# A change to a kernel

A Trainium2 kernel in Tile. Each change is traced through the code before it is run; then its result is given, and at the end why.

## The inputs

From the reference program:

~~~python
D_MODEL = 1024
BATCH = 1
SEQ = 512
DEPTH = 1
D_RNN = 1024
RNN_BLOCKS = 4
RNN_BW = D_RNN // RNN_BLOCKS
CONV_W = 4
LRU_C = 8.0
ATT_GROUPS = ((128, 1), (512, 4), (2048, 16))
N_GROUPS = len(ATT_GROUPS)
ATT_HEADS = 8
ATT_HEAD_DIM = 64
ATT_W = ATT_HEADS * ATT_HEAD_DIM
ATT_BLOCK = 128
OFF_XR = 0
OFF_YR = OFF_XR + D_RNN
OFF_Q = OFF_YR + D_RNN
OFF_K = OFF_Q + N_GROUPS * ATT_W
OFF_V = OFF_K + N_GROUPS * ATT_W
OFF_GA = OFF_V + N_GROUPS * ATT_W
OFF_GB = OFF_GA + D_MODEL
N_IN = OFF_GB + D_MODEL
N_EXPERTS = 32
TOP_K = 4
D_FF = D_MODEL
SWIGLU_ALPHA = 1.702
SWIGLU_LIMIT = 7.0
MOE_BLOCK = 128
PLE_DIM = 256
ALPHA = (2.0 * DEPTH) ** 0.25
BETA = (8.0 * DEPTH) ** -0.25
LN_EPS = 1e-5
kernel_name = 'hybrid_rglru_dilated_attn_moe_deepnorm'
_first_inputs = setup_inputs
_narrow_inputs = setup_inputs
~~~

The reference program's inputs, by name, type and shape:

~~~text
x: float32 [1, 512, 1024]
p: float32 [1, 1, 512, 256]
w_in: float32 [1, 1024, 8704]
conv_w: float32 [1, 4, 1024]
conv_b: float32 [1, 1024]
w_rg: float32 [1, 4, 256, 256]
b_rg: float32 [1, 1024]
w_ig: float32 [1, 4, 256, 256]
b_ig: float32 [1, 1024]
lru_lambda: float32 [1, 1024]
w_rnn_out: float32 [1, 1024, 1024]
w_att_out: float32 [1, 512, 1024]
w_out: float32 [1, 1024, 1024]
ln1_g: float32 [1, 1024]
ln1_b: float32 [1, 1024]
w_router: float32 [1, 1024, 32]
b_router: float32 [1, 32]
w_gate: float32 [1, 32, 1024, 1024]
b_gate: float32 [1, 32, 1024]
w_up: float32 [1, 32, 1024, 1024]
b_up: float32 [1, 32, 1024]
w_down: float32 [1, 32, 1024, 1024]
b_down: float32 [1, 32, 1024]
ln2_g: float32 [1, 1024]
ln2_b: float32 [1, 1024]
w_ple: float32 [1, 256, 1024]
w_ple_gate: float32 [1, 1024, 1024]
b_ple_gate: float32 [1, 1024]
ln3_g: float32 [1, 1024]
ln3_b: float32 [1, 1024]
~~~

## The kernel

This version passes the check below. Parts that the changes do not touch are left out, as marked.

~~~python
import math
from collections import deque
from contextlib import ExitStack
import concourse.bass as bass
import concourse.tile as tile
from concourse import mybir
from concourse.masks import make_identity
F32 = mybir.dt.float32
F32R = mybir.dt.float32r
BF16 = mybir.dt.bfloat16
I32 = mybir.dt.int32
U32 = mybir.dt.uint32
AF = mybir.ActivationFunctionType
OP = mybir.AluOpType
AX = mybir.AxisListType
PSUM = bass.MemoryType.PSUM
S = 512
D = 1024
KT = D // 128
R = 4
HEADS = 8
NG = 3
AW = 512
OFF_XR, OFF_YR, OFF_Q, OFF_K, OFF_V, OFF_GA, OFF_GB = 0, 1024, 2048, 3584, 5120, 6656, 7680
# ... lines 25 to 31 stand in the diff
class InOrder:
    def __init__(self, tc, engine):
        self.tc, self.engine, self.on = tc, engine, False
    def __getattr__(self, name):
        method = getattr(self.engine, name)
        def call(*args, **kw):
            ins = method(*args, **kw)
            return self.tc.keep_in_program_order(ins) if self.on else ins
        return call
class TwoBanks:
    def __init__(self, tiles):
        self.tiles = tiles
    def __getitem__(self, key):
        return self.tiles[key[1].start // 512]
def build(tc, a, out):
    nc = tc.nc
    V, A, T = [InOrder(tc, engine) for engine in (nc.vector, nc.scalar, nc.tensor)]
    G = nc.gpsimd
    w_in = a["w_in"][0]
    def hi_lo(hi, lo, src):
        A.activation(hi, src, AF.Copy)
        V.tensor_tensor(lo, src, hi.bitcast(F32), op=OP.subtract)
    def mm3(ps, lhs, rhs, first, last):
        T.matmul(ps, lhs[0], rhs[0], start=first, stop=False)
        T.matmul(ps, lhs[0], rhs[1], start=False, stop=False)
        T.matmul(ps, lhs[1], rhs[0], start=False, stop=last)
    stacks = []
    def stack():
        stacks.append(ExitStack())
        return stacks[-1]
    top = stack()
    const = top.enter_context(tc.tile_pool(name="const", bufs=1))
# ... lines 64 to 71 stand in the diff
    def w_load(parts, kt=KT):
        n = sum(p.shape[1] for p in parts)
        raw = wp.tile([128, kt, n], F32, name="wraw", bufs=2)
        c = 0
        for p in parts:
            m = p.shape[1]
            nc.sync.dma_start(raw[:, :, c:c + m], p.rearrange("(k p) n -> p k n", p=128))
            c += m
        return raw
    def w_split(raw, into=None):
        _, kt, n = raw.shape
        if into is None:
            into = [wp.tile([128, kt, n], F32R, name=name) for name in ("whi", "wlo")]
        hi, lo = into
        for k in range(0, kt, 4):
            c = slice(k, min(k + 4, kt))
            hi_lo(hi[:, c], lo[:, c], raw[:, c])
        return hi, lo
    def w_unit(parts, kt=KT, into=None):
        return w_split(w_load(parts, kt), into)
    def run_units(units):
        ws = [w_unit(*units[0][:2])]
        for n, (_, _, use) in enumerate(units):
            if n + 1 < len(units):
                ws.append(w_unit(*units[n + 1][:2]))
            use(ws[n])
    bgu = const.tile([128, D], F32R, name="bgu")
# ... lines 99 to 101 left out
    xth = xtp.tile([128, KT, S], F32R, name="xth")
    xtl = xtp.tile([128, KT, S], F32R, name="xtl")
    x_v = a["x"][0].rearrange("(r i) d -> i r d", r=R)
    out_v = out[0].rearrange("(r i) d -> i r d", r=R)
    def project(ps, w, m, ks=range(KT)):
        c = slice(m * 128, m * 128 + 128)
        for k in ks:
            mm3(ps, (w[0][:, k, c], w[1][:, k, c]), (xth[:, k], xtl[:, k]), k == 0, k == KT - 1)
# ... lines 110 to 115 left out
    ot = [o_tile(p) for p in range(4)]
    att = stack()
    ap_ = att.enter_context(tc.tile_pool(name="att", bufs=2))
    mk = att.enter_context(tc.tile_pool(name="mask", bufs=1))
    dr = att.enter_context(tc.tile_pool(name="attd", bufs=2, space=bass.MemoryType.DRAM))
    ps_p = att.enter_context(tc.tile_pool(name="psp", bufs=2, space=PSUM))
# ... lines 122 to 129 stand in the diff
        di = mt.tile([128, 256], I32, name="di")
        G.iota(di, pattern=[[-1, 256]], base=128, channel_multiplier=1)
        df = mt.tile([128, 256], F32, name="df")
        V.tensor_copy(df, di)
        d4 = mt.tile([128, 128], I32, name="d4")
        V.tensor_scalar(d4, di[:, 128:], 3, None, op0=OP.bitwise_and)
# ... lines 136 to 138 left out
        V.tensor_scalar(t0, df, 0.0, None, op0=OP.is_ge)
        V.tensor_scalar(mask12[:, 0], t0[:, 128:], 1.0, -NEG, op0=OP.subtract, op1=OP.mult)
        V.scalar_tensor_tensor(d4f, d4f, 0.0, t0[:, 128:], op0=OP.is_equal, op1=OP.mult)
        V.tensor_scalar(mask12[:, 1], d4f, 1.0, -NEG, op0=OP.subtract, op1=OP.mult)
        V.scalar_tensor_tensor(t0, df, 128.0, t0, op0=OP.is_le, op1=OP.mult)
        V.tensor_scalar(mask0, t0, 1.0, -NEG, op0=OP.subtract, op1=OP.mult)
# ... lines 145 to 148 left out
    def qkv_items(p, st):
        def cols(off, g, n=128):
            return w_in[:, off + g * AW + p * 128: off + g * AW + p * 128 + n]
        def to_q(g, ps):
            A.activation(st["q"][:, g], ps, AF.Copy)
        def to_k(g, ps):
            A.activation(st["k"][0:64, g, 0], ps[0:64], AF.Copy)
            V.tensor_copy(st["k"][64:128, g, 1], ps[64:128])
        def qk_item(n, ps=None):
            if n == 0:
                st["q"] = ap_.tile([128, NG, S], F32, name="q")
                st["k"] = ap_.tile([128, NG, 2, S], F32, name="k")
                G.memset(st["k"][64:128, :, 0], 0.0)
                G.memset(st["k"][0:64, :, 1], 0.0)
            todo = [(OFF_Q, 0, to_q), (OFF_Q, 1, to_q), (OFF_Q, 2, to_q),
                    (OFF_K, 0, to_k), (OFF_K, 1, to_k), (OFF_K, 2, to_k)]
            if ps is None:
# ... lines 166 to 168 left out
                project(ps, st["w"], n % (st["w"][0].shape[2] // 128))
            todo[n][2](todo[n][1], ps)
        def v_item(n, first):
            key = "v0" if first else "v12"
            if n == 0:
                st["w"] = w_unit([cols(OFF_V, 0, 256)] if first else [cols(OFF_V, 1), cols(OFF_V, 2)])
                st[key] = ap_.tile([128, R, 256], F32, name=key)
# ... lines 176 to 182 left out
        its = [lambda ps=None, n=n: qk_item(n, ps) for n in range(6)] + [lambda n=n: v_item(n, False) for n in (0, 2)]
# ... lines 184 to 195 left out
    def att_a(p, n, st):
# ... lines 197 to 200 left out
        lo = 0 if n else 128
# ... lines 202 to 211 left out
        for side, (s, mask, c) in enumerate(((s0, mask0, lo), (s12, mask12.rearrange("p a b -> p (a b)"), 0))):
# ... lines 213 to 217 left out
            for h in range(2):
                A.activation(m[:, h, c:], m[:, h, c:], AF.Exp, bias=nm[:, side, h:h + 1], scale=0.125,
                             accum_out=stat[:, side, n, 2 + h:3 + h])
# ... lines 221 to 230 left out
    def att_b(n, sm):
        pts = []
        for side in range(2):
            bs = range(2) if n or side else (1,)
            tp = ps_t.tile([128, 2, 2, 128], F32, name="pt")
# ... lines 236 to 238 left out
            pt = ap_.tile([128, 2, 2, 128], F32, name=f"pt{side}")
# ... lines 240 to 258 left out
    def att_d(p, st):
        own, other = st["st"], st["other"]
# ... lines 261 to 266 left out
        A.activation(e, e, AF.Exp, scale=0.125)
# ... lines 268 to 273 left out
        V.tensor_tensor(u, u, z[:, :, :, :, None].to_broadcast([128, 2, R, 2, 64]), op=OP.mult)
        oT = ps_o.tile([128, S], F32, name="oT")
        for side in range(2):
            for n in range(R):
                T.matmul(oT[:, (cls if side else blk)(n)], u[:, side, n].rearrange("p h d -> p (h d)"), ident,
                         start=side == 0 and n == 0, stop=side == 1 and n == R - 1)
        A.activation(ot[p], oT, AF.Copy)
    sts = [dict() for _ in range(4)]
    its = qkv_items(0, sts[0])
    for engine in (V, A, T):
        engine.on = True
    x4, raw = [], []
    for q in range(4):
        x4.append(gh_tile(q).rearrange("p a b -> p (a b)").rearrange("p (r c) -> p r c", r=R))
        nc.sync.dma_start(x4[q], x_v[:, :, q * 256:q * 256 + 256])
        if q == 0:
            raw.append(w_load([w_in[:, OFF_Q:OFF_Q + 128]]))
    raw.append(w_load([w_in[:, OFF_Q + AW:OFF_Q + AW + 128]]))
    for q in range(4):
        for kk in range(2):
            k = 2 * q + kk
            tp = ps_t.tile([128, S], F32, name="pt")
            for r in range(R):
                T.transpose(tp[:, r * 128:(r + 1) * 128], x4[q][:, r, kk * 128:kk * 128 + 128], ident)
            hi_lo(xth[:, k], xtl[:, k], tp)
        if q == 0:
            w = w_split(raw[0])
# ... lines 301 to 303 left out
    project(ps, w, 0, (KT - 2, KT - 1))
    gh = [gh_tile(n) for n in range(4)]
    sts[0]["w"] = w_split(raw[1])
    its[0](ps)
    for engine in (V, A, T):
        engine.on = False
    for it in its[1:]:
# ... lines 311 to 319 stand in the diff
            for _ in range(2):
                if fill:
                    fill.popleft()()
            if prev:
                att_c(*prev)
            pts = att_b(n, sm)
# ... lines 326 to 337 left out
    gates = [[mg_tile(j, c) for c in range(KT)] for j in range(2)]
    mgh, mgl = [None] * KT, [None] * KT
# ... lines 340 to 342 left out
    ghh = fp.tile([128, KT, S], F32R, name="ghh", bufs=1)
# ... lines 344 to 346 left out
    ps_g = mid_ps.enter_context(tc.tile_pool(name="psg", bufs=4, space=PSUM))
# ... lines 348 to 352 left out
    for n, name in enumerate(("conv_b", "b_rg", "b_ig", "lru_lambda")):
        nc.sync.dma_start(pr[32 + 8 * n:40 + 8 * n], a[name][0].rearrange("(c p) -> c p", p=128))
    tp = ps_g.tile([128, 64], F32, name="pg")
    T.transpose(tp, pr, ident[:64, :64])
    par = r1.tile([128, 8, 8], F32, name="par")
    V.tensor_copy(par.rearrange("p j c -> p (j c)"), tp)
# ... lines 359 to 391 left out
    def rnn_out(n, w):
# ... lines 393 to 396 left out
                ps = ps_g.tile([128, S], F32, name="pg")
# ... lines 398 to 400 left out
        V.tensor_tensor(g, g, xc[n], op=OP.mult)
# ... lines 402 to 404 left out
        A.activation(r, r, AF.Exp, scale=-2.0)
        A.activation(q, q, AF.Sqrt)
        V.scalar_tensor_tensor(q, r, 1.0, q, op0=OP.add, op1=OP.mult)
        V.tensor_tensor(q, q, g, op=OP.mult)
        for m in range(2):
            V.tensor_tensor_scan(q[:, m], r[:, m], q[:, m], 0.0, OP.mult, OP.add)
        V.tensor_tensor(q, gh[n], q, op=OP.mult)
        lo = gh_tile(n, F32R)
        hi_lo(ghh[:, 2 * n:2 * n + 2], lo, q)
        ghl.extend(lo[:, m] for m in range(2))
        if n == 0:
            for p in range(4):
                lo = (r if p < 2 else g)[:, p % 2]
# ... lines 418 to 459 left out
    def branch(w, u, src, g, after):
        kt = len(src[1])
        for m in range(2):
            c = slice(m * 128, m * 128 + 128)
            ps = ps_p.tile([128, S], F32, name="pp")
            for k in range(kt):
                mm3(ps, (w[0][:, k, c], w[1][:, k, c]), (src[0][:, k], src[1][k]), k == 0, k == kt - 1)
            V.tensor_tensor(g[2 * u + m], g[2 * u + m], ps, op=OP.mult)
            after(2 * u + m)
    def merge(c):
        g = fp.tile([128, S], F32, name="g")
        V.tensor_tensor(g, gates[0][c], gates[1][c], op=OP.add)
        mgh[c], mgl[c] = [mg_tile(j, c, F32R) for j in range(2)]
        hi_lo(mgh[c], mgl[c], g)
    units = []
    for u in range(4):
        units.append((cols(a["w_att_out"][0], u), 4, lambda w, u=u: branch(
            w, u, (oth, otl), gates[1], lambda c: None)))
    for u in range(4):
        units.append((cols(a["w_rnn_out"][0], u), KT, lambda w, u=u: branch(w, u, (ghh, ghl), gates[0], merge)))
# ... lines 480 to 484 left out
    ring = stack()
    w3 = ring.enter_context(tc.tile_pool(name="w3", bufs=1))
    wr_p = ring.enter_context(tc.tile_pool(name="ring", bufs=2))
    mo = stack()
    mp = mo.enter_context(tc.tile_pool(name="moe1", bufs=1))
    slots = {"wraw": (wp, 2), "ring": (wr_p, 4), "ringb": (wr_p, 2)}
    order = deque(["ring"] * 4 + ["ring2"] * 2 + ["wraw"] * 2 + ["ringb"] * 2)
    w_n = [0]
    def w_pair(shape):
        w_n[0] += 1
        pool = w3 if w_n[0] % 3 == 0 else wp
        return [pool.tile(shape, F32R, name=name) for name in ("whi", "wlo")]
    def slot(tag, shape, dt=F32):
        pool, m = slots[tag]
        return pool.tile(shape, dt, name=tag, tag=tag, bufs=m)
# ... lines 500 to 517 stand in the diff
    rt = x1_st.enter_context(tc.tile_pool(name="rt", bufs=2))
    acc = mp.tile([128, R, D], F32, name="acc")
    x1 = acc
    epst = mp.tile([128, 1], F32, name="epst")
    V.memset(epst, EPS)
    ps_r = ps_g
    def bcast(ap, shape):
        return ap.to_broadcast(shape)
    def row(src):
        return src.rearrange("(o d) -> o d", o=1)
    def norm(pool, x, st, g, b):
# ... lines 529 to 531 left out
        A.activation(rs, mv[:, 1:2], AF.Sqrt, bias=epst)
        V.scalar_tensor_tensor(x, x, mv[:, 0:1], g, op0=OP.subtract, op1=OP.mult)
        V.reciprocal(rs, rs)
        V.scalar_tensor_tensor(x, x, rs, b, op0=OP.mult, op1=OP.add)
    ln1 = x1p.tile([128, 2, D], F32, name="ln1")
    for j, name in enumerate(("ln1_g", "ln1_b")):
        nc.sync.dma_start(ln1[:, j], bcast(row(a[name][0]), [128, D]))
    for r in range(R):
        nc.sync.dma_start(x1[:, r], x_v[:, r])
    st1 = x1p.tile([128, R, 4, 6], F32, name="st1")
    wro = x1p.tile([128, KT, E], F32, name="wro")
    nc.sync.dma_start(wro, a["w_router"][0].rearrange("(p k) e -> p k e", k=KT))
    bro = x1p.tile([E, 1], F32, name="bro")
    nc.sync.dma_start(bro, a["b_router"][0].rearrange("(e o) -> e o", o=1))
    ie = x1p.tile([128, E], F32, name="ie")
# ... lines 547 to 567 stand in the diff
        xt1 = rt.tile([128, KT, 128], F32, name="xt1", bufs=1)
        xv = x1[:, r].rearrange("p (q k) -> p k q", k=KT)
        for j in range(2):
            tp = ps_r.tile([128, 4, 128], F32, name="pg")
            for k in range(4):
                T.transpose(tp[:, k], xv[:, 4 * j + k], ident)
            if j:
                V.tensor_copy(xt1[:, 4 * j:4 * j + 4], tp)
            else:
                A.activation(xt1[:, 4 * j:4 * j + 4], tp, AF.Copy)
        lp = ps_r.tile([E, 128], F32, name="pg")
        for k in range(KT):
            T.matmul(lp, wro[:, k], xt1[:, k], start=k == 0, stop=k == KT - 1)
        lT = rt.tile([E, 128], F32, name="lT")
        A.activation(lT, lp, AF.Identity, bias=bro)
        lq = ps_r.tile([128, E], F32, name="pg")
        T.transpose(lq, lT, ident[:E, :E])
        lg = rt.tile([128, E], F32, name="lg")
        V.tensor_copy(lg, lq)
        v8 = rt.tile([128, 8], F32, name="v8", bufs=R)
        i8 = rt.tile([128, 8], U32, name="i8")
        V.max(v8, lg)
        V.max_index(i8, v8, lg)
# ... lines 591 to 635 stand in the diff
        wo.append(w_unit(cols(a["w_out"][0], u), into=into))
    pw = w_unit([a["w_ple"][0]], kt=2, into=[slot("ringb", [128, 2, D], F32R) for _ in range(2)])
    p4 = slot("wraw", [128, R, PLE])
    nc.sync.dma_start(p4, a["p"][0, 0].rearrange("(r i) c -> i r c", r=R))
    pT = [x1p.tile([128, 2, S], F32R, name=f"pT{j}") for j in range(2)]
    for k in range(2):
        tp = ps_r.tile([128, S], F32, name="pg")
        for r in range(R):
            T.transpose(tp[:, r * 128:r * 128 + 128], p4[:, r, k * 128:k * 128 + 128], ident)
        hi_lo(pT[0][:, k], pT[1][:, k], tp)
    load_next(2)
    for r in range(R):
        t = slice(r * 128, r * 128 + 128)
        for u in range(4):
            c = slice(u * 256, u * 256 + 256)
            ps = ps_p.tile([128, 256], F32, name="pp")
            for k in range(KT):
                mm3(ps, (mgh[k][:, t], mgl[k][:, t]), (wo[u][0][:, k], wo[u][1][:, k]), k == 0, k == KT - 1)
            V.scalar_tensor_tensor(x1[:, r, c], x1[:, r, c], ALPHA, ps, op0=OP.mult, op1=OP.add)
            V.bn_stats(st1[:, r, u], x1[:, r, c])
        norm(x1p, x1[:, r], st1[:, r], ln1[:, 0], ln1[:, 1])
        A.dma_start(tab[t, 0:D], x1[:, r])
        if r:
            route(r - 1)
    mg_st.close()
# ... lines 661 to 682 stand in the diff
        T.transpose(tq, gd[:, r], ident)
        A.activation(gst[0:E, c], tq, AF.Copy)
        A.activation(gst[E:2 * E, c], tq, AF.Copy)
        V.tensor_tensor(gst[2 * E:3 * E, c], tq, gst[0:E, c].bitcast(F32), op=OP.subtract)
    pv = w_pair([128, 4, 512])
    for r in range(R):
        c = slice(r * 128, r * 128 + 128)
        for j in range(2):
# ... lines 691 to 694 left out
            A.activation(pv[j][:, r].bitcast(F32), ps, AF.Copy)
            nc.sync.dma_start(pled[c, h], pv[j][:, r].bitcast(F32))
    load_next(2)
    x1_st.close()
    mid_ps.close()
    wk_st = stack()
    mw = wk_st.enter_context(tc.tile_pool(name="mw", bufs=2))
    ps_g = wk_st.enter_context(tc.tile_pool(name="psg", bufs=1, space=PSUM))
    ps_u = wk_st.enter_context(tc.tile_pool(name="psu", bufs=1, space=PSUM))
# ... lines 704 to 709 stand in the diff
        v = src.rearrange("p (q k) -> p k q", k=KT)
        tp = ps_t.tile([128, KT, 128], F32, name="pt")
        for k in range(KT):
            T.transpose(tp[:, k], v[:, k], ident)
        for j in range(2):
            c = slice(4 * j, 4 * j + 4)
            if whole:
                A.activation(into[0][:, c], tp[:, c], AF.Copy)
# ... lines 718 to 758 stand in the diff
                load_next(1)
            if between:
                between(q)
    C7 = 7.0 / (1.0 + math.exp(-1.702 * 7.0))
# ... lines 763 to 782 stand in the diff
            A.activation(yh[:, h], ps[:, h], AF.Copy, scale=wt)
            V.scalar_tensor_tensor(yl[:, h], ps[:, h], wt, yh[:, h].bitcast(F32), op0=OP.mult, op1=OP.subtract)
        return yh, yl, put
    def down_mm(e, between=None):
        if e == E - 1:
            ps = ps_g.tile([128, D], F32, name="pg")
        else:
# ... lines 790 to 821 stand in the diff
            if e + 2 < E:
# ... lines 823 to 866 stand in the diff
                    times(ps, lhs, (-1, k))
                    if bias:
                        br = mw.tile([128, D], F32, name="yh", bufs=1)
                        nc.sync.dma_start(br, a[bias][0, de].to_broadcast([128, D]))
                        V.tensor_tensor(br, br, ps, op=OP.add)
                    if k == "g":
                        A.activation(h, br, AF.Gelu_apprx_sigmoid)
                    elif k == "u":
                        V.tensor_scalar(br, br, 7.0, -7.0, op0=OP.min, op1=OP.max)
                        V.tensor_scalar(br, br, 1.0, None, op0=OP.add)
                        V.scalar_tensor_tensor(h, h, C7, br, op0=OP.min, op1=OP.mult)
# ... lines 878 to 884 stand in the diff
    gather(1)
    index(2)
    gate_mm(0)
# ... lines 888 to 897 stand in the diff
    wg = []
    wgv = a["w_ple_gate"][0].rearrange("(p k) n -> p k n", k=KT)
    loads += [(E - 1, "d", q) for q in range(4)]
    for u in range(4):
        t = slot("ring2", WG) if u < 2 else w3.tile(WG, F32, name=("whi", "wlo")[u - 2])
        nc.sync.dma_start(t, wgv[:, :, u * 256:u * 256 + 256])
        wg.append(t)
        if u % 2:
            load_next(2)
    def ln_rows(names, tag):
        t = slot(tag, [128, 2, D])
        for j, name in enumerate(names):
            nc.sync.dma_start(t[:, j], bcast(row(a[name][0]), [128, D]))
        return t[:, 0], t[:, 1]
    def rows_of(src, tag):
        got = []
        for r in range(R):
            if r % 2 == 0:
                t = slot(tag, [128, 2, D])
# ... lines 917 to 923 stand in the diff
    lns.append(ln_rows(("ln3_g", "ln3_b"), "ring"))
    scratch = slot("ring", [128, 2, D])
    def wg_split(u):
        if u < 2:
            pair = [wp.tile(WG, F32R, name=name) for name in ("whi", "wlo")]
        elif u == 2:
            pair = [slot("ring2", WG, F32R) for _ in range(2)]
        else:
            pair = [w3.tile(WG, F32R, name="whi"), wg_lo]
        hi_lo(*pair, wg[u])
        wg[u] = pair
    def in_down(q):
# ... lines 936 to 952 stand in the diff
                bias_rows(sums[q][:, h], q, h)
# ... lines 954 to 963 stand in the diff
    st3 = mp.tile([128, 4, 6], F32, name="st3")
    def place_last(r):
        if r == 2:
            sums.append(ps_g.tile([128, D], F32, name="pg"))
        elif r == 3:
            sums.append(TwoBanks([ps_y.tile([128, 512], F32, name="py") for _ in HS]))
        for h in HS:
# ... lines 971 to 973 left out
            place(ps, E - 1, r, h, False, True)
    def mean(r, n):
        nm = rest[:, n, r, 0:1]
        V.tensor_tensor(nm, part[:, n, r, 0:1], part[:, n, r, 1:2], op=OP.add)
        V.tensor_scalar(nm, nm, -1.0 / D, None, op0=OP.mult)
    def add_sums(r):
        for j, h in enumerate(HS):
            V.tensor_tensor_reduce(acc[:, r, h], acc[:, r, h], sums[r][:, h], 1.0, 0.0, OP.add, OP.add,
                                   part[:, 0, r, j:j + 1])
        mean(r, 0)
    def norm_a(r, n):
        nm, sq, rs = [rest[:, n, r, j:j + 1] for j in range(3)]
        A.activation(scratch[:, 0], acc[:, r], AF.Square, bias=nm, accum_out=sq)
        V.scalar_tensor_tensor(scratch[:, 1], acc[:, r], nm, lns[n][0], op0=OP.add, op1=OP.mult)
    def norm_b(r, n):
        sq, rs = [rest[:, n, r, j:j + 1] for j in (1, 2)]
        A.activation(rs, sq, AF.Sqrt, scale=1.0 / D, bias=epst)
        V.reciprocal(rs, rs)
        V.scalar_tensor_tensor(acc[:, r], scratch[:, 1], rs, lns[n][1], op0=OP.mult, op1=OP.add)
    def columns(r, u, ps, x):
        hi, lo = wg[u]
        T.matmul(ps, selb[96:128], bdn[96:128, u * 256:u * 256 + 256], start=True, stop=False)
        for k in range(KT):
            mm3(ps, (x[0][:, k], x[1][:, k]), (hi[:, k], lo[:, k]), False, k == KT - 1)
    def embed(r, ps, c, g, **kw):
        A.activation(g[:, c], ps, AF.Sigmoid)
        V.tensor_tensor(g[:, c], g[:, c], plev[r][:, c], op=OP.mult)
        V.scalar_tensor_tensor(acc[:, r, c], acc[:, r, c], ALPHA, g[:, c], op0=OP.mult, op1=OP.add, **kw)
    def embed_block(r):
        g = mw.tile([128, D], F32, name="sg", bufs=1)
# ... lines 1004 to 1018 left out
    for r in range(R - 1):
        pss.append((ps_g if r % 2 else ps_u).tile([128, D], F32, name="pg" if r % 2 else "pu"))
# ... lines 1021 to 1037 left out
    ps4 = [ps_g.tile([128, D], F32, name="pg"), ps_t.tile([128, D], F32, name="pt")]
    ps4 = [ps[:, 0:256] for ps in ps4 + [ps_y.tile([128, 512], F32, name="py") for _ in range(2)]]
# ... lines 1040 to 1046 left out
            g = mw.tile([128, D], F32, name="sg", bufs=1)
# ... lines 1048 to 1077 left out
~~~

## The check

Each version is built for the chip and then run in the instruction-level simulator with its race detector on. The run must end, and the outputs must be finite and agree with the reference within bounds. A version can fail by a data race, a semaphore race, a deadlock, NaN or inf, wrong values, a read of memory that it has not written, or a refusal by the build. The simulator fills memory that was never written with NaN and refuses most reads of bytes that still belong to an earlier tile. Tile gives a tile its slot at its first write; tiles of one tag take their slots in the order in which the code first writes them, while other ready work may be reordered; a deadlock over slots is found when the kernel is built.

## Change 1, to the kernel above

~~~diff
--- before.py
+++ after.py
@@ -25,7 +25,7 @@
 E = 32
 TOP = 4
 PLE = 256
-TAB = D + E
+SM = 64
 ALPHA = 2.0 ** 0.25
 EPS = 1e-5
 NEG = -1e30
@@ -64,8 +64,9 @@
     ident = const.tile([128, 128], F32, name="ident")
     make_identity(nc, ident)
     dram = top.enter_context(tc.tile_pool(name="dram", bufs=1, space=bass.MemoryType.DRAM))
-    tab = dram.tile([S, TAB], F32, name="tab")
-    ybuf = dram.tile([S + 128, D], F32, name="ybuf")
+    tab = dram.tile([S, D], F32, name="tab")
+    gtab = dram.tile([S, E], F32, name="gtab")
+    yall = dram.tile([E * 128, D], F32, name="yall")
     pled = dram.tile([S, D], F32, name="pled")
     phase1 = stack()
     wp = phase1.enter_context(tc.tile_pool(name="w", bufs=2))
@@ -122,8 +123,6 @@
     ps_s = att.enter_context(tc.tile_pool(name="pss", bufs=2, space=PSUM))
     ps_t = att.enter_context(tc.tile_pool(name="pst", bufs=2, space=PSUM))
     ps_o = att.enter_context(tc.tile_pool(name="pso", bufs=1, space=PSUM))
-    zero = mk.tile([128, 256], F32, name="zero")
-    G.memset(zero, 0.0)
     mask0 = mk.tile([128, 256], F32, name="mask0")
     mask12 = mk.tile([128, 2, 128], F32, name="mask12")
     with tc.tile_pool(name="mtmp", bufs=1) as mt:
@@ -311,9 +310,6 @@
         it()
     prev = None
     for p in range(4):
-        if p == 1:
-            tc.keep_in_program_order(A.dma_start(ybuf.rearrange("(p a) (b d) -> p (a b) d", p=128, d=256),
-                                                 zero[:, None, :].to_broadcast([128, (S + 128) // 32, 256])))
         fill = deque(qkv_items(p + 1, sts[p + 1]) if p + 1 < 4 else gate_items())
         for n in range(R):
             sm = att_a(p, n, sts[p])
@@ -500,18 +496,24 @@
     def next_slot(shape):
         order.rotate(-1)
         return slot(order[-1], shape)
-    mats = {}
+    mats, regs = {}, {}
     srcs = {"g": a["w_gate"][0], "u": a["w_up"][0], "d": a["w_down"][0]}
     loads = deque([(0, "g"), (0, "u")])
     for e in range(E):
         loads += [(e + 1, "g"), (e, "d"), (e + 1, "u")] if e < E - 2 else []
     loads += [(E - 1, "g"), (E - 1, "u"), (E - 2, "d")]
     loads = deque((e, k, q) for e, k in loads for q in range(4))
+    perm = mp.tile([1, E], I32, name="perm")
     def load_next(n=4):
         for _ in range(min(n, len(loads))):
             e, k, q = loads.popleft()
             t = next_slot([128, 2, D])
-            nc.sync.dma_start(t, srcs[k][e].rearrange("(p k) f -> p k f", k=KT)[:, 2 * q:2 * q + 2])
+            if e and e not in regs:
+                regs[e] = nc.values_load(perm[0:1, e:e + 1], engines=[mybir.EngineType.SP], min_val=0, max_val=E - 1,
+                                         skip_runtime_bounds_check_because="a permutation of the experts")
+            src = srcs[k][bass.ds(regs[e], 1)].rearrange("o (p k) f -> p (o k) f", k=KT) if e else \
+                srcs[k][0].rearrange("(p k) f -> p k f", k=KT)
+            nc.sync.dma_start(t, src[:, 2 * q:2 * q + 2])
             mats[e, k, q] = t
     x1_st = stack()
     x1p = x1_st.enter_context(tc.tile_pool(name="x1", bufs=1))
@@ -547,21 +549,38 @@
     G.iota(ie, pattern=[[1, E]], base=0, channel_multiplier=0, allow_small_or_imprecise_dtypes=True)
     ip = mp.tile([128, 1], F32, name="ip")
     G.iota(ip, pattern=[[0, 1]], base=0, channel_multiplier=1, allow_small_or_imprecise_dtypes=True)
-    iS = mp.tile([128, S], F32, name="iS")
-    G.iota(iS, pattern=[[1, S]], base=0, channel_multiplier=0, allow_small_or_imprecise_dtypes=True)
-    eyeS = mp.tile([128, E], F32R, name="eyeS")
-    for j in range(2):
-        V.tensor_tensor(eyeS[64 * j:64 * j + 64], ident[64 * j:64 * j + 64, 64 * j:64 * j + E],
-                        ident[64 * j:64 * j + 64, 64 * j + E:64 * j + 2 * E], op=OP.add)
+    ip2 = mp.tile([128, 1], F32, name="ip2")
+    V.tensor_scalar(ip2, ip, 63.5, -64.0, op0=OP.is_gt, op1=OP.mult)
+    V.tensor_tensor(ip2, ip2, ip, op=OP.add)
+    two = mp.tile([128, SM], F32, name="two")
+    V.tensor_tensor(two, ident[:, 0:SM], ident[:, SM:128], op=OP.add)
+    first = mp.tile([128, 1], F32R, name="first")
+    V.memset(first.bitcast(F32), 0.0)
+    V.memset(first.bitcast(F32)[0:1], 1.0)
+    pick = mp.tile([128, E], F32R, name="pick")
+    V.memset(pick.bitcast(F32), 0.0)
+    pickb = {k: mp.tile([128, E], F32R, name="pick_" + k) for k in "gu"}
+    for t in pickb.values():
+        V.memset(t.bitcast(F32), 0.0)
+    half = x1p.tile([E, E // 2, 2], F32, name="half")
+    V.memset(half[:, :, 0], 1.0)
+    V.memset(half[:, :, 1], 0.5)
     selb = mp.tile([128, 128], F32R, name="selb")
     V.memset(selb.bitcast(F32)[96:128], 0.0)
     V.memset(selb.bitcast(F32)[96:98], 1.0)
     mT = x1p.tile([E, S], F32, name="mT")
-    one = x1p.tile([E, S], F32, name="one")
+    one = x1p.tile([E, 1], F32, name="one")
     V.memset(one, 1.0)
+    eidx = x1p.tile([E, 1], F32, name="eidx")
+    V.tensor_scalar(eidx, ip[0:E], 0.25, None, op0=OP.add)
+    own = x1p.tile([E, 1], F32, name="own")
+    V.scalar_tensor_tensor(own, ident[0:E, 0:1], -1e5, ip[0:E], op0=OP.mult, op1=OP.add)
     gst = mp.tile([96, S], F32R, name="gst")
-    cum = mp.tile([E, S], F32R, name="cum")
+    cum = mp.tile([128, S], F32R, name="cum")
+    V.memset(cum.bitcast(F32), 0.0)
     gd = x1p.tile([128, R, E], F32, name="gd")
+    ohs = mp.tile([128, R, TOP, E], F32, name="ohs")
+    evs = mp.tile([128, R, TOP], F32, name="evs")
     picks = []
     def route(r):
         c = slice(r * 128, r * 128 + 128)
@@ -591,45 +610,56 @@
         idf = rt.tile([128, TOP], F32, name="idf")
         V.tensor_copy(idf, i8[:, :TOP])
         sh = [128, TOP, E]
-        oh = rt.tile(sh, F32, name="oh", bufs=R)
+        oh = ohs[:, r]
         V.tensor_tensor(oh, bcast(ie[:, None, :], sh), bcast(idf[:, :, None], sh), op=OP.is_equal)
         mm = rt.tile([128, E], F32, name="mm")
         V.tensor_reduce(mm, oh.rearrange("p k e -> p e k"), axis=AX.X, op=OP.add)
         tq = ps_r.tile([E, 128], F32, name="pg")
         T.transpose(tq, mm, ident)
         V.tensor_copy(mT[:, c], tq)
-        picks.append((v8, oh))
+        picks.append(v8)
     def weigh(r):
-        v8, oh = picks[r]
+        v8, oh, ev = picks[r], rt.tile([128, TOP, E], F32, name="oh"), evs[:, r]
         sh = [128, TOP, E]
         nv = rt.tile([128, 1], F32, name="nv")
         V.tensor_scalar(nv, v8[:, 0:1], -1.0, None, op0=OP.mult)
-        ev = rt.tile([128, TOP], F32, name="ev")
         es = rt.tile([128, 1], F32, name="es")
         A.activation(ev, v8[:, :TOP], AF.Exp, bias=nv, accum_out=es)
         V.reciprocal(es, es)
         V.tensor_scalar(ev, ev, es, None, op0=OP.mult)
-        V.tensor_tensor(oh, oh, bcast(ev[:, :, None], sh), op=OP.mult)
+        V.tensor_tensor(oh, ohs[:, r], bcast(ev[:, :, None], sh), op=OP.mult)
         V.tensor_reduce(gd[:, r], oh.rearrange("p k e -> p e k"), axis=AX.X, op=OP.add)
-        A.dma_start(tab[r * 128:r * 128 + 128, D:], gd[:, r])
+        A.dma_start(gtab[r * 128:r * 128 + 128], gd[:, r])
+    def small(e):
+        return e % 2 == 1
     def on_chip(e):
-        return e % 2 == 1 or e >= E - 2
+        return e >= E - 2
     sel = {}
     def index(e, cb=None, junk=None):
         if cb is None:
             cb = ps_y.tile([128, S], F32, name="py")
-            junk = mw.tile([128, S], F32, name="u1", bufs=1)
-        T.matmul(cb, bcast(eyeS[0:E, e:e + 1], [E, 128]), cum, start=True, stop=True)
+            junk = cb
+        T.matmul(cb, bcast(pick[:, e:e + 1] if e else first, [128, 128]), cum, start=True, stop=True)
         pos = mp.tile([128, 1], F32, name="pos", bufs=5)
-        V.tensor_scalar(junk, cb, ip, None, op0=OP.is_le, op1=OP.add, accum_out=pos)
+        V.tensor_scalar(junk, cb, ip2 if small(e) else ip, None, op0=OP.is_le, op1=OP.add, accum_out=pos)
         idx = mp.tile([128, 1], I32, name="idx", bufs=3)
         V.tensor_copy(idx, pos)
         sel[e] = [pos, idx]
+    def fetch(into, src, idx, n=128):
+        G.indirect_dma_start(out=into[:n], out_offset=None, in_=src,
+                             in_offset=bass.IndirectOffsetOnAxis(ap=idx[:n], axis=0),
+                             bounds_check=src.shape[0] - 1, oob_is_err=False)
     def gather(e):
         idx = sel[e][1]
-        G.indirect_dma_start(out=xg, out_offset=None, in_=tab,
-                             in_offset=bass.IndirectOffsetOnAxis(ap=idx[:, :1], axis=0),
-                             bounds_check=S - 1, oob_is_err=False)
+        if small(e):
+            fetch(xgs, tab, idx, SM)
+        else:
+            fetch(xg, tab, idx)
+        if on_chip(e):
+            wtg = mp.tile([128, E], F32, name="wtg", bufs=2)
+            G.memset(wtg, 0.0)
+            fetch(wtg, gtab, idx)
+            sel[e].append(wtg)
     wo = []
     for u in range(4):
         into = w_pair([128, KT, 256]) if u < 3 else [slot("ring", [128, KT, 256], F32R) for _ in range(2)]
@@ -661,22 +691,80 @@
     mr_st = stack()
     mr = mr_st.enter_context(tc.tile_pool(name="mr", bufs=2, side="right"))
     slots["ring2"] = (mr, 2)
-    xg = mr.tile([128, TAB], F32, name="xg", bufs=1)
+    xg = mr.tile([128, D], F32, name="xg", bufs=1)
     G.memset(xg, 0.0)
+    xgs = mr.tile([128, D], F32, name="xgs", bufs=1)
+    G.memset(xgs, 0.0)
     load_next(6)
     for r in range(R - 1):
         weigh(r)
     route(R - 1)
     weigh(R - 1)
-    V.tensor_tensor_scan(cum, one, mT, 0.0, OP.mult, OP.add)
+    V.tensor_tensor_scan(cum[0:E], bcast(one, [E, S]), mT, 0.0, OP.mult, OP.add)
     index(0, ps_r.tile([128, S], F32, name="pg"), rt.tile([128, S], F32, name="xt1", bufs=1))
     gather(0)
+    def col(name):
+        return x1p.tile([E, 1], F32, name=name)
+    n_e = cum.bitcast(F32)[0:E, S - 1:S]
+    key, keyq, rank, pos_e, t16, cap = [col(n) for n in ("key", "keyq", "rank", "pos_e", "t16", "cap")]
+    ones = x1p.tile([E, 128], F32, name="ones")
+    V.memset(ones, 1.0)
+    V.tensor_scalar(key, n_e, 32.0, own, op0=OP.mult, op1=OP.subtract)
+    V.tensor_scalar(keyq, key, 0.25, None, op0=OP.add)
+    def across(v, n):
+        dg = x1p.tile([E, E], F32, name="dg", bufs=2)
+        V.tensor_scalar(dg, ident[:E, :E], v, None, op0=OP.mult)
+        ps = ps_r.tile([n, E], F32, name="pg")
+        T.matmul(ps, ones[:, 0:n], dg, start=True, stop=True)
+        return ps
+    jk = x1p.tile([E, E], F32, name="jk")
+    V.tensor_scalar(jk, across(key, E), keyq, None, op0=OP.is_gt, op1=OP.add, accum_out=rank)
+    V.tensor_scalar(t16, rank, E / 2 - 0.5, None, op0=OP.is_gt)
+    V.tensor_scalar(pos_e, t16, float(1 - E), None, op0=OP.mult)
+    V.scalar_tensor_tensor(pos_e, rank, 2.0, pos_e, op0=OP.mult, op1=OP.add)
+    V.tensor_scalar(cap, t16, float(SM - 128), 128.0, op0=OP.mult, op1=OP.add)
+    V.tensor_scalar(pick[0:E], ie[0:E], pos_e, None, op0=OP.is_equal)
+    pk = pick.bitcast(F32)[0:E]
     tq = ps_r.tile([1, E], F32, name="pg")
-    T.transpose(tq, cum[:, S - 1:S].bitcast(F32), ident[:E, :E])
+    T.matmul(tq, eidx, pk, start=True, stop=True)
+    V.tensor_copy(perm, tq)
+    hv = half.rearrange("e a b -> e (a b)")
+    V.tensor_tensor(pickb["g"][0:E], pk, hv, op=OP.mult)
+    for k, p in (("g", E), ("u", 2 * E), ("u", 3 * E)):
+        V.tensor_copy(pickb[k][p:p + E], pickb["g"].bitcast(F32)[0:E])
+    V.tensor_tensor(t16, n_e, cap, op=OP.subtract)
+    tq = ps_r.tile([1, E], F32, name="pg")
+    T.transpose(tq, t16, ident[:E, :E])
     big = mp.tile([1, 1], F32, name="big")
     V.tensor_reduce(big, tq, axis=AX.X, op=OP.max)
+    V.tensor_scalar(big, big, 0.0, None, op0=OP.max)
     bigi = mp.tile([1, 1], I32, name="bigi")
     V.tensor_copy(bigi, big)
+    capd = dram.tile([E, 1], F32, name="capd")
+    G.dma_start(capd, cap)
+    rows = mp.tile([128, 3, E], F32, name="rows")
+    V.tensor_copy(rows[:, 0], across(pos_e, 128))
+    V.tensor_copy(rows[:, 2], across(cap, 128))
+    V.tensor_scalar(rows[:, 1], rows[:, 0], 128.0, -1.0, op0=OP.mult, op1=OP.add)
+    cT = x1p.tile([128, R, E], F32, name="cT")
+    for r in range(R):
+        tq = ps_r.tile([128, E], F32, name="pg")
+        T.transpose(tq, cum.bitcast(F32)[0:E, r * 128:r * 128 + 128], ident[:E, :E])
+        V.tensor_copy(cT[:, r], tq)
+    sh = [128, R, E]
+    far = x1p.tile(sh, F32, name="far")
+    V.tensor_tensor(far, cT, bcast(rows[:, 2:3], sh), op=OP.is_gt)
+    V.scalar_tensor_tensor(cT, far, 8192.0, cT, op0=OP.mult, op1=OP.add)
+    V.tensor_tensor(cT, cT, bcast(rows[:, 1:2], sh), op=OP.add)
+    yrow = x1p.tile([128, R * TOP], F32, name="yrow")
+    for r in range(R):
+        where = rt.tile([128, TOP, E], F32, name="oh")
+        V.tensor_tensor(where, ohs[:, r], bcast(cT[:, r:r + 1], [128, TOP, E]), op=OP.mult)
+        V.tensor_reduce(yrow[:, r * TOP:r * TOP + TOP], where, axis=AX.X, op=OP.add)
+    ev = evs.rearrange("p r k -> p (r k)")
+    V.scalar_tensor_tensor(ev, yrow, float((E - 2) * 128) - 0.5, ev, op0=OP.is_lt, op1=OP.mult)
+    yidx = mp.tile([128, R * TOP], I32, name="yidx")
+    V.tensor_copy(yidx, yrow)
     for r in range(R):
         c = slice(r * 128, r * 128 + 128)
         tq = ps_r.tile([E, 128], F32, name="pg")
@@ -704,6 +792,8 @@
     ps_y = wk_st.enter_context(tc.tile_pool(name="psy", bufs=2, space=PSUM))
     ps_t = wk_st.enter_context(tc.tile_pool(name="pst", bufs=1, space=PSUM))
     HS = [slice(0, 512), slice(512, 1024)]
+    iS = mw.tile([128, S], F32, name="iS", bufs=1)
+    G.iota(iS, pattern=[[1, S]], base=0, channel_multiplier=0, allow_small_or_imprecise_dtypes=True)
     def turn(name, src, n, whole=False):
         pool = mw if n else mr
         into = [pool.tile([128, KT, 128], F32 if whole else F32R, name=name + p, bufs=1) for p in ("h" if whole else "hl")]
@@ -718,41 +808,57 @@
             else:
                 hi_lo(into[0][:, c], into[1][:, c], tp[:, c])
         return into
+    def halves(name, src):
+        t = mw.tile([128, KT, 128], F32R, name=name + "h", bufs=1)
+        hi_lo(t[:, :, 0:SM], t[:, :, SM:], src)
+        return [t]
     def take(e):
-        wt = mw.tile([128, 1], F32, name="wt")
-        V.tensor_copy(wt, xg[:, D + e:D + e + 1])
-        sel[e][1] = wt
-        if not on_chip(e):
-            pos = sel[e][0]
-            far = mw.tile([128, 1], F32, name="far")
-            V.tensor_scalar(far, pos, float(S), ip, op0=OP.is_ge, op1=OP.mult)
-            sidx = mw.tile([128, 1], I32, name="sidx")
-            V.tensor_tensor(sidx, pos, far, op=OP.add)
-            sel[e].append(sidx)
-        xT[e] = turn("x", xg[:, :D], e % 2)
+        if on_chip(e):
+            wt = mw.tile([128, 1], F32, name="wt")
+            junk = mw.tile([128, E], F32, name="oh", bufs=1)
+            V.scalar_tensor_tensor(junk, rows[:, 0], float(e), sel[e][2], op0=OP.is_equal, op1=OP.mult, accum_out=wt)
+            sel[e][1] = wt
+        if small(e):
+            tp = ps_t.tile([128, KT, 128], F32, name="pt")
+            v = xgs.rearrange("p (q k) -> p k q", k=KT)
+            for k in range(KT):
+                T.transpose(tp[:, k], v[:, k], ident)
+            xT[e] = halves("x", tp[:, :, 0:SM])
+        else:
+            xT[e] = turn("x", xg, 0)
+    def fold(ps):
+        s = mw.tile([128, KT, 128], F32, name="gs", bufs=1)
+        for j, h in enumerate(HS):
+            A.activation(s[:, :, j * 64:j * 64 + 64], ps[:, h].rearrange("p (q k) -> p k q", k=KT), AF.Copy)
+        def to_psum():
+            tp = ps_t.tile([128, KT, SM], F32, name="pt")
+            for k in range(KT):
+                T.matmul(tp[:, k], s[:, k], two, start=True, stop=True)
+            return tp
+        return to_psum
     def times(ps, lhs, key, bias=None, between=None):
         e = key[0]
+        whole = lhs[0].dtype == F32 or key == (E - 1, "d")
         if bias is not None:
             for h in HS:
-                T.matmul(ps[:, h], bcast(eyeS[bias:bias + 64, e:e + 1], [64, 128]), bgu[bias:bias + 64, h],
-                         start=True, stop=False)
+                T.matmul(ps[:, h], bcast(pickb[bias][:, e:e + 1], [128, 128]), bgu[:, h], start=True, stop=False)
         for q in range(4):
             raw = mats.pop((*key, q))
-            if len(lhs) > 1:
+            if not whole:
                 hi, lo = w_pair([128, 2, D])
                 if e >= 0:
                     hi_lo(hi, lo, raw)
                 else:
                     for kk, part in enumerate(raw):
                         hi_lo(hi[:, kk], lo[:, kk], part)
-                terms = ((0, hi), (0, lo), (1, hi))
+                terms = ((lhs[0], hi), (lhs[0], lo)) + tuple((x, hi) for x in lhs[1:])
             else:
-                terms = ((0, raw),)
+                terms = ((lhs[0].bitcast(F32), raw),)
             for kk in range(2):
                 k = 2 * q + kk
                 for n, (x, w) in enumerate(terms):
                     for h in HS:
-                        T.matmul(ps[:, h], lhs[x][:, k], w[:, kk, h],
+                        T.matmul(ps[:, h], x[:, k], w[:, kk, h],
                                  start=bias is None and k == 0 and n == 0,
                                  stop=k == KT - 1 and n == len(terms) - 1)
             if e >= 0:
@@ -763,20 +869,37 @@
     xT, sg, hT, ys = {}, {}, {}, {}
     def gate_mm(e, between=None):
         ps = ps_g.tile([128, D], F32, name="pg")
-        times(ps, xT[e], (e, "g"), 0, between)
+        times(ps, xT[e], (e, "g"), "g", between)
+        if small(e):
+            sg[e] = fold(ps)
+            return
         sg[e] = mw.tile([128, D], F32, name="sg", bufs=1)
         for h in HS:
             A.activation(sg[e][:, h], ps[:, h], AF.Gelu_apprx_sigmoid)
+    def gelu(e):
+        tp = sg[e]()
+        sg[e] = mw.tile([128, KT, SM], F32, name="sg", bufs=1)
+        A.activation(sg[e], tp, AF.Gelu_apprx_sigmoid)
     def up_mm(e, between):
         ps = ps_u.tile([128, D], F32, name="pu")
-        times(ps, xT.pop(e), (e, "u"), 64, between)
+        times(ps, xT.pop(e), (e, "u"), "u", between)
+        if small(e):
+            return fold(ps)
         s = sg.pop(e)
         for h in HS:
             V.tensor_scalar(ps[:, h], ps[:, h], 8.0, -6.0, op0=OP.min, op1=OP.max)
         for h in HS:
             V.scalar_tensor_tensor(s[:, h], s[:, h], C7, ps[:, h], op0=OP.min, op1=OP.mult)
         return s
-    def finish(ps, pos, wt, names=("yh", "yl", "put")):
+    def hidden(e, up):
+        if small(e):
+            tp, s = up(), sg.pop(e)
+            V.tensor_scalar(tp, tp, 8.0, -6.0, op0=OP.min, op1=OP.max)
+            V.scalar_tensor_tensor(s, s, C7, tp, op0=OP.min, op1=OP.mult)
+            hT[e] = halves("h", s)
+        else:
+            hT[e] = turn("h", up, 1, e == E - 2)
+    def finish(ps, pos, wt, names=("yh", "gs", "xh")):
         yh, yl, put = [mw.tile([128, n], F32R, name=name, bufs=1) for name, n in zip(names, (D, D, S))]
         V.tensor_scalar(put, iS, pos, None, op0=OP.is_equal)
         for h in HS:
@@ -790,32 +913,34 @@
             ps = TwoBanks([ps_y.tile([128, 512], F32, name="py") for _ in range(2)])
         times(ps, hT.pop(e), (e, "d"), None, between)
         if e == E - 2:
-            ys[e] = finish(ps, *sel.pop(e), ("hh", "hl", "u1"))
-        elif on_chip(e):
-            ys[e] = finish(ps, *sel.pop(e))
+            ys[e] = finish(ps, *sel.pop(e)[:2], ("hh", "hl", "sg"))
+        elif e == E - 1:
+            ys[e] = finish(ps, *sel.pop(e)[:2])
+        elif small(e):
+            y, low = [mw.tile([SM, D], F32, name=name, bufs=1) for name in ("yh", "gs")]
+            for h in HS:
+                A.activation(low[:, h], ps[:, h][SM:], AF.Copy)
+                V.tensor_tensor(y[:, h], ps[:, h][:SM], low[:, h], op=OP.add)
+            G.dma_start(yall[e * 128:e * 128 + SM], y)
         else:
-            pos, wt, sidx = sel.pop(e)
             y = mw.tile([128, D], F32, name="yh", bufs=1)
             for h in HS:
-                A.activation(y[:, h], ps[:, h], AF.Copy, scale=wt)
-            G.indirect_dma_start(out=ybuf, out_offset=bass.IndirectOffsetOnAxis(ap=sidx[:, :1], axis=0),
-                                 in_=y, in_offset=None, bounds_check=S + 127, oob_is_err=True,
-                                 compute_op=OP.add)
+                A.activation(y[:, h], ps[:, h], AF.Copy)
+            G.dma_start(yall[e * 128:e * 128 + 128], y)
     def place(ps, e, r, h, first, last):
         yh, yl, put = ys[e]
         c = slice(r * 128, r * 128 + 128)
         T.matmul(ps, put[:, c], yh[:, h], start=first, stop=False)
         T.matmul(ps, put[:, c], yl[:, h], start=False, stop=last)
-    def combine(e, r):
-        for h in HS:
-            ps = ps_y.tile([128, 512], F32, name="py")
-            place(ps, e, r, h, True, True)
-            if e == 1:
-                V.scalar_tensor_tensor(acc[:, r, h], acc[:, r, h], ALPHA, ps, op0=OP.mult, op1=OP.add)
-            elif e < 0:
-                V.scalar_tensor_tensor(acc[:, r, h], ps, 1.0 / ALPHA, acc[:, r, h], op0=OP.mult, op1=OP.add)
-            else:
-                V.tensor_tensor(acc[:, r, h], acc[:, r, h], ps, op=OP.add)
+    got = {}
+    def bring(r, k):
+        n = r * TOP + k
+        if n % 2 == 0:
+            got[n // 2] = slot(("ringb", "ring")[n // 2 % 2], [128, 2, D])
+        fetch(got[n // 2][:, n % 2], yall, yidx[:, n:n + 1])
+    def add(r, k):
+        n = r * TOP + k
+        V.scalar_tensor_tensor(acc[:, r], got[n // 2][:, n % 2], evs[:, r, k:k + 1], acc[:, r], op0=OP.mult, op1=OP.add)
     def in_up(e, q):
         if q == 2 and e + 1 < E:
             take(e + 1)
@@ -823,44 +948,62 @@
                 gather(e + 2)
         if q == 3 and e + 3 < E:
             index(e + 3)
+        if e == E - 2:
+            if q == 0:
+                for tag in ("ringb", "ringb", "ring", "ring"):
+                    order.remove(tag)
+            for n in (2 * q, 2 * q + 1):
+                bring(n // TOP, n % TOP)
     def in_gate(e, q, up):
-        if e - 1 in ys:
-            combine(e - 1, q)
-        if q == 2:
-            hT[e] = turn("h", up, 1, e == E - 2)
+        if e == 1:
+            V.tensor_scalar(acc[:, q], acc[:, q], ALPHA, None, op0=OP.mult)
+        if q == (1 if small(e) else 2):
+            hidden(e, up)
+        if e == E - 2:
+            add(0, q)
+            bring(2, q)
+    def in_down_mm(e, q):
+        if q == 1 and small(e + 1):
+            gelu(e + 1)
+    def in_last_up(q):
+        add(1, q)
+        bring(3, q)
     index(1)
     most = nc.values_load(bigi[0:1, 0:1], min_val=0, max_val=S,
                           skip_runtime_bounds_check_because="a count of tokens")
-    with tc.If(most > 128):
+    with tc.If(most > 0):
         cumd = dram.tile([E, S], F32, name="cumd")
         eyed = dram.tile([E, E], F32, name="eyed")
-        nc.sync.dma_start(cumd, cum.bitcast(F32))
+        nc.sync.dma_start(cumd, cum.bitcast(F32)[0:E])
         nc.sync.dma_start(eyed, ident[0:E, 0:E])
-        sl = mw.tile([128, 1], F32, name="sl", bufs=1)
-        for b in range(1, S // 128):
-            V.tensor_scalar(sl, ip, float(b * 128), None, op0=OP.add)
+        sl, sl0 = [mw.tile([128, 1], F32, name=name, bufs=1) for name in ("sl", "sl0")]
+        for b in range((S - SM) // 128 + 1):
+            V.tensor_scalar(sl0, ip, float(b * 128), None, op0=OP.add)
             with tc.For_i(0, E, 1) as e:
                 de = bass.ds(e, 1)
-                cb = mw.tile([128, S], F32, name="u1", bufs=1)
+                cb = mw.tile([128, S], F32, name="hl", bufs=1)
                 nc.sync.dma_start(cb, cumd[de].to_broadcast([128, S]))
+                nc.sync.dma_start(sl, capd[de].to_broadcast([128, 1]))
+                V.tensor_tensor(sl, sl, sl0, op=OP.add)
                 pos = mw.tile([128, 1], F32, name="gpos", bufs=1)
                 V.tensor_scalar(cb, cb, sl, None, op0=OP.is_le, op1=OP.add, accum_out=pos)
                 idx = mw.tile([128, 1], I32, name="gidx", bufs=1)
                 V.tensor_copy(idx, pos)
-                G.indirect_dma_start(out=xg, out_offset=None, in_=tab,
-                                     in_offset=bass.IndirectOffsetOnAxis(ap=idx[:, :1], axis=0),
-                                     bounds_check=S - 1, oob_is_err=False)
+                fetch(xg, tab, idx)
+                wtg = mw.tile([128, E], F32, name="gwtg", bufs=1)
+                V.memset(wtg, 0.0)
+                fetch(wtg, gtab, idx)
                 oh = mw.tile([128, E], F32, name="oh", bufs=1)
                 nc.sync.dma_start(oh, eyed[de].to_broadcast([128, E]))
                 wt = mw.tile([128, 1], F32, name="gwt", bufs=1)
-                V.tensor_tensor(oh, oh, xg[:, D:], op=OP.mult)
+                V.tensor_tensor(oh, oh, wtg, op=OP.mult)
                 V.tensor_reduce(wt, oh, axis=AX.X, op=OP.add)
-                lhs = turn("x", xg[:, :D], 1)
+                lhs = turn("x", xg, 0)
                 h = mw.tile([128, D], F32, name="sg", bufs=1)
                 for k, bias in (("g", "b_gate"), ("u", "b_up"), ("d", None)):
                     src = srcs[k][de].rearrange("o (p k) f -> p (o k) f", k=KT)
                     for q in range(4):
-                        mats[-1, k, q] = [mr.tile([128, D], F32, name=name, bufs=1) for name in ("xh", "xl")]
+                        mats[-1, k, q] = [mw.tile([128, D], F32, name=name, bufs=1) for name in ("xh", "gs")]
                         for kk, t in enumerate(mats[-1, k, q]):
                             G.dma_start(t, src[:, 2 * q + kk])
                     ps = {"g": ps_g, "u": ps_u, "d": ps_g}[k].tile([128, D], F32, name={"g": "pg", "u": "pu", "d": "pg"}[k])
@@ -878,7 +1021,10 @@
                         lhs = turn("h", h, 1)
                 ys[-1] = finish(ps, pos, wt)
                 for r in range(R):
-                    combine(-1, r)
+                    for c in HS:
+                        ps = ps_y.tile([128, 512], F32, name="py")
+                        place(ps, -1, r, c, True, True)
+                        V.scalar_tensor_tensor(acc[:, r, c], ps, 1.0 / ALPHA, acc[:, r, c], op0=OP.mult, op1=OP.add)
         del ys[-1]
         gather(0)
     take(0)
@@ -888,10 +1034,10 @@
     for e in range(E - 1):
         up = up_mm(e, lambda q: in_up(e, q))
         gate_mm(e + 1, lambda q: in_gate(e, q, up))
-        ys.pop(e - 1, None)
         if e < E - 2:
-            down_mm(e)
-    up = up_mm(E - 1, lambda q: None)
+            down_mm(e, lambda q: in_down_mm(e, q))
+    gelu(E - 1)
+    up = up_mm(E - 1, in_last_up)
     for engine in (V, A, T):
         engine.on = True
     WG = [128, KT, 256]
@@ -917,7 +1063,6 @@
             nc.sync.dma_start(t[:, r % 2], src[r * 128:r * 128 + 128])
             got.append(t[:, r % 2])
         return got
-    yb = rows_of(ybuf, "ringb")
     lns = [ln_rows(("ln2_g", "ln2_b"), "wraw")]
     wg_lo = slot("wraw", WG, F32R)
     plev = rows_of(pled, "ring")
@@ -936,17 +1081,16 @@
         if q == 0:
             wg_split(0)
         if q == 1:
-            hT[E - 1] = turn("x", up, 0, True)
+            hidden(E - 1, up)
         if q == 2:
             wg_split(1)
+        add(2, q)
     down_mm(E - 2, in_down)
     sums = [ps_u.tile([128, D], F32, name="pu"), TwoBanks([ps_y.tile([128, 512], F32, name="py") for _ in HS])]
     def bias_rows(ps, r, h):
         T.matmul(ps, gst[:, r * 128:r * 128 + 128], bdn[0:96, h], start=True, stop=False)
         place(ps, E - 2, r, h, False, False)
     tiny = mp.tile([128, 1], F32, name="tiny")
-    def add_rows(r):
-        V.tensor_tensor(acc[:, r], acc[:, r], yb[r], op=OP.add)
     def in_last(q):
         if q < 2:
             for h in HS:
@@ -954,10 +1098,7 @@
             wg_split(q + 2)
         elif q == 2:
             A.activation(tiny, epst, AF.Sqrt)
-            add_rows(0)
-        else:
-            for r in range(1, R):
-                add_rows(r)
+        add(3, q)
     down_mm(E - 1, in_last)
     part = mp.tile([128, 2, R, 2], F32, name="part")
     rest = mp.tile([128, 2, R, 3], F32, name="rest")
~~~

### Trace

1. The diff, hunk by hunk.
- Constants: `TAB` goes, `SM = 64` comes.
- DRAM: `tab` is [512, 1024]; `gtab` [512, 32] and `yall` [4096, 1024] are new; `ybuf` goes.
- The `zero` tile and the DMA that zeroed `ybuf` go.
- `load_next` takes expert numbers from `perm` through SP registers.
- Tiles `ip2`, `two`, `first`, `pick`, `pickb`, `half`, `own`, `ohs`, `evs` come and `eyeS` goes; `cum` grows to 128 partitions.
- `route`, `weigh`, `index`, `gather`: odd positions use 64 rows in `xgs`; the last two also fetch `wtg`.
- A ranking block fills `pick`, `perm`, `rows` and `yidx` and masks `evs`.
- `take`, `halves`, `fold`, `times`, `hidden`, `down_mm`: the split small-expert path.
- `bring` and `add` replace `combine` and `yb`; slots `ringb` and `ring` are reused.
- The overflow branch is now `most > 0`, with block starts from `capd`.

2. Is `perm` read before it is written? `loads` begins with `(0, "g")` and `(0, "u")`, four quarters each, 8 loads. Before `V.tensor_copy(perm, tq)` the code calls `load_next(2)` and `load_next(6)`: exactly 8, all for expert 0, which takes no register. The next `load_next(2)` comes after the copy and pops `(1, "g", 0)`. The read follows the write.

3. Is the permutation sound? `own` makes the key of expert 0 larger by 1e5, so its rank is 0. Other keys are 32 times the count less the index, hence distinct by at least 1. `across(key, E)` puts key n in every row, and the accumulated `is_gt` gives ranks 0 to 31. Ranks 0..15 give positions 0, 2, .., 30; rank 16 gives 32 - 31 = 1; rank 31 gives 31. `pick[expert, position]` is one-hot, and `eidx` at index + 0.25 converts to the index either way. `index(0)` uses `first`, set on row 0. Position 0 agrees with expert 0.

4. Does the small path add up? `ip2` is p for p < 64 and p - 64 above. `halves` puts hi in columns 0..63 and lo in 64..127, so the product's two row halves must be summed. `fold` writes `s[:, k, j*64+q]` from 512 = 64 × 8 columns, and `two` sums rows p and p + 64 by matmul into [128, 8, 64] fp32, 2 KiB, one bank. Its eight `start=True` groups each finish with one matmul and occupy disjoint columns; by the Trainium skill's page on PSUM, clearing the bits does not alter data already written, so nothing is lost. The bias carries 0.5 at odd positions through `half`, once for each half. For position 31, `put` matches both halves to the same token and sums them. Values hold.

5. New operands. `junk = cb` makes VectorE read and write one fp32 PSUM tile, a 4-byte write. The shift in `A.activation(low[:, h], ps[:, h][SM:])` starts at partition 64 and writes from 0, on lane boundaries of 32. GpSimd touches only SBUF and DRAM in `fetch` and the new memsets. No illegal operand appears.

6. Slots of `got`. Tiles 0 to 7 alternate `ringb` and `ring`. In `in_up(30, q)`, `bring` fills n = 0..7, tiles 0..3. In `in_gate(30, 0)`, `bring(2, 0)` is n = 8, tile 4, on `ringb`, which has two buffers held by tiles 0 and 2. Does it wait on something behind it? It waits for `add(0, 0)` and `add(0, 1)`; the second is a VectorE instruction coded later, needing only tile 0 and `acc`, not tile 4. GpSimd waits and VectorE proceeds. No cycle here.

7. Who writes `yall`? The only writers are in `down_mm`:
`G.dma_start(yall[e * 128:e * 128 + SM], y)` and `G.dma_start(yall[e * 128:e * 128 + 128], y)`.
The first two arms of that chain, `e == E - 2` and `e == E - 1`, put the result into `ys` and write nothing to DRAM. For e = 0: rows 0..127. For e = 1: rows 128..191. For e = 29: rows 3712..3775. Rows 3840..4095 are written by nobody. The name is new, so unchanged left-out lines cannot write it, and the zeroing DMA that `ybuf` had has been removed without a successor for `yall`.

8. Which rows does `bring` read? `rows[:, 1]` is pos_e × 128 - 1, and `cT` holds the inclusive count. Middle trip: position 14, fifth token, gives 14 × 128 - 1 + 5 = 1796, written by `down_mm(14)`. Position 29, first token: 3712, written. Position 30, first token: 3840 - 1 + 1 = 3840. Position 31, first token: 3968. The fetch has `bounds_check=src.shape[0] - 1`, which is 4095, so 3840 and 3968 are in bounds and their rows are transferred.

9. Does anything keep these rows out of `acc`? The line
`V.scalar_tensor_tensor(ev, yrow, float((E - 2) * 128) - 0.5, ev, op0=OP.is_lt, op1=OP.mult)`
sets the weight to 0 for yrow ≥ 3839.5. `yidx` is copied from the unaltered `yrow`, so the fetch still takes place. Then `add` does
`V.scalar_tensor_tensor(acc[:, r], got[n // 2][:, n % 2], evs[:, r, k:k + 1], acc[:, r], op0=OP.mult, op1=OP.add)`,
that is, row × 0 + acc. In the simulator a never-written DRAM row holds NaN, and NaN × 0 is NaN. A zero weight is no shield.

10. Do such tokens occur? Position 30 is rank 15 of 32 by token count. There are 512 × 4 = 2048 picks, mean 64 per expert, so rank 15 has tokens on any ordinary router. Each such token has one of its four k entries in rows 3840 and up. If that entry's fetch hands on NaN, the token's `acc` row becomes NaN at `add(r, k)`, and ln2, the gate and the output follow from that row.

11. A second place: tokens beyond `cap` get 8192 added, so their index exceeds 4095 and the fetch skips that row, leaving the `got` row with the old bytes of a reused slot before `add` reads it. That needs a count above 64 at an odd position or above 128 at an even one, so it depends on the data. Fetches otherwise follow writers: `down_mm(29)` is coded before `in_up(30, 0)`, and Tile orders accesses of the DRAM tile.

12. Weighing. The reads of rows 3840..4095 occur on every schedule, as soon as any token chose the experts at the last two positions; the overflow case is only possible. The fault is a read of unwritten DRAM, and it is expected to be seen as NaN, since the memory is filled with NaN and in bounds. The forecast is NaN reaching `acc` through the zero-weighted rows, with a reported uninitialised read as the nearest alternative.

Verdict before the run: it produces NaN or inf (chance of passing: 6 in 100).

### Result

The version deadlocked.

~~~text
DeadlockException: Deadlock detected!
Tile hh_15024 (needed by I-15028, InstActivation from kernel.py::38) is waiting for a slot of tag 'hh' (without tag= or offset=, a tile's tag is its name) of pool 'mw' (bufs=1); all of that tag's slots are held by hh_15006.
Tile wraw_14966 (needed by I-14967, InstDMACopy from kernel.py::1056) is waiting for a slot of tag 'wraw' (without tag= or offset=, a tile's tag is its name) of pool 'w' (bufs=2); all of that tag's slots are held by wraw_14962, wraw_14964.
If the tiles on a line above must be live at the same time, raise bufs= for their tag or give some of them another tag.
  line 1215, in kernel: with tile.TileContext(nc) as tc:
~~~

## Trying a fix

Pool `mw` has one slot for tag `hh`. By its number, above the ln2 tile wraw_14966, the holder hh_15006 is `hT[31]`, made by `halves("h", s)` in `hidden` during `down_mm(E - 2)`. hh_15024 is the `yh` of `finish` for expert 30. I-15028 waits for the matmuls of `down_mm(E - 1)`, but TensorE, in program order, first reaches the `place` calls of `in_last`, which read that `yh`: a cycle. The wraw line follows: its holders are expert 31's last down quarters. The change replaced `turn("x", up, 0, True)`. `hT[31]` needs a tag free until `finish(31)`; `xh` is, after `up_mm(31)`. Separately, steps 7 to 11 show zero-weight fetches of unwritten or skipped rows; their index becomes row 0, which is always written.

~~~diff
--- before.py
+++ after.py
@@ -764,4 +764,5 @@
     ev = evs.rearrange("p r k -> p (r k)")
     V.scalar_tensor_tensor(ev, yrow, float((E - 2) * 128) - 0.5, ev, op0=OP.is_lt, op1=OP.mult)
+    V.scalar_tensor_tensor(yrow, yrow, float((E - 2) * 128) - 0.5, yrow, op0=OP.is_lt, op1=OP.mult)
     yidx = mp.tile([128, R * TOP], I32, name="yidx")
     V.tensor_copy(yidx, yrow)
@@ -897,5 +898,5 @@
             V.tensor_scalar(tp, tp, 8.0, -6.0, op0=OP.min, op1=OP.max)
             V.scalar_tensor_tensor(s, s, C7, tp, op0=OP.min, op1=OP.mult)
-            hT[e] = halves("h", s)
+            hT[e] = halves("x" if e == E - 1 else "h", s)
         else:
             hT[e] = turn("h", up, 1, e == E - 2)
~~~

With `hT[31]` in `xh`, the `yh` of expert 30 waits only for its own finished matmuls. `put` of expert 31 later takes `xh`, after the last reads of `hT[31]`. No tag grows and no tile is added. Masking `yrow` after the weights keeps every fetch on a written, finite row. The remaining risk is the tail: `put` of expert 30 sits in `sg`, which `embed_block` reuses, and the order there rests on left-out lines. A pass is somewhat likelier than not. Chance of passing: 66 in 100.

The patched version passed the check.

The pass confirms that moving `hT[31]` to `xh` removes the build's cycle; the patched version was not run on a chip. The patch cures the fault for the check and keeps the 64-row split. The `yrow` mask was never run alone, so neither its need nor the NaN it guards against is proven. The worry about `sg` did not come true.

## Why change 1 failed

The deciding rule comes from the code and the message: one `hh` slot, filled in code order, under kept program order. With `engine.on = True`, TensorE cannot move the matmuls of quarters 1 to 3 ahead of the `place` calls that follow quarter 0, so the slot is never freed. Before the change, `turn("x", up, 0, True)` protected these lines: it kept `hT[31]` in `mr`, apart from the `hh` that `finish(E - 2)` asks for.

On a chip. The build stops while the instructions are being ordered, so no program exists and nothing reaches a chip.

The trace in hindsight. No step visited the `hidden` hunk's tag for e = 31. Step 6 tested only the `got` slots and ended "No cycle here"; step 5 checked operands, not slots. The removed line `hT[E - 1] = turn("x", up, 0, True)` and the `("hh", "hl", "sg")` list for `finish(E - 2)` were both printed, as was `bufs=1`. Following the `hh` tag through `hT[30]`, `hT[31]` and `ys[30]` would have shown `ys[30]` needed while `hT[31]` was still being read.

Steps 7 to 10 found something else: rows 3840 to 4095 have no writer, yet are fetched and multiplied by 0. NaN from that is likely but was never run: the build stopped first, and the patched version sends those indices to row 0.

Step 11's skipped fetch depends on the data. The same mask redirects it. Step 12 ranked run-time faults without a build-time slot check, and its forecast of NaN for this run, with the verdict drawn from it, was false.

To carry over. When a change moves a long-lived tile to another pool or name, list every tile of the new tag with its last reader, above all with `bufs=1` and engines kept in program order. Check that no tile that must take the slot of an earlier one is needed, in an order that cannot change, before the earlier one's last read.
